# A change to a kernel

A Trainium2 kernel in raw Bass. Each change is traced through the code before it is run; then its result is given, and at the end why.

## The inputs

From the reference program:

~~~python
D_MODEL = 1024
BATCH = 1
SEQ = 1024
DEPTH = 1
DEC_BATCH = 1
DEC_SEQ = 32
PAST_LEN = 512
CHUNK = 64
N_META = 16
Q_BLOCK = 128
META_PAD = Q_BLOCK - N_META
RET_HEADS = 4
RET_QK_DIM = D_MODEL // 8
RET_V_DIM = D_MODEL // 4
RET_QK_W = RET_HEADS * RET_QK_DIM
RET_V_W = RET_HEADS * RET_V_DIM
FOX_HEADS = 8
FOX_DIM = D_MODEL // 8
FOX_W = FOX_HEADS * FOX_DIM
D_FF = 4 * D_MODEL
ROPE_BASE = 10000.0
EPS = 1e-6
NEG_INF = -1e30
IN_SIZES = (RET_QK_W, RET_QK_W, RET_V_W, RET_V_W, FOX_W, FOX_W, FOX_W, FOX_HEADS, D_MODEL, D_MODEL)
IN_W = 2 * RET_QK_W + 2 * RET_V_W + 3 * FOX_W + FOX_HEADS + 2 * D_MODEL
kernel_name = "hybrid_retention_fox_stream_step"
_drawn_inputs = setup_inputs
def setup_inputs(seed: int = 0) -> dict:
    key = jax.random.key(seed)
    ks = jax.random.split(key, 20)
    nrm = jax.random.normal
    x_prompt = nrm(ks[0], (BATCH, SEQ, D_MODEL), jnp.float32)
    x_sample = nrm(ks[1], (DEC_BATCH, DEC_SEQ, D_MODEL), jnp.float32)
    state_ret = 0.3 * nrm(ks[2], (DEPTH, DEC_BATCH, RET_HEADS, RET_QK_DIM, RET_V_DIM), jnp.float32)
    cache_fox_k = nrm(ks[3], (DEPTH, DEC_BATCH, PAST_LEN, FOX_HEADS, FOX_DIM), jnp.float32)
    cache_fox_v = nrm(ks[4], (DEPTH, DEC_BATCH, PAST_LEN, FOX_HEADS, FOX_DIM), jnp.float32)
    b_forget = jnp.linspace(1.0, 5.0, FOX_HEADS, dtype=jnp.float32)[None, :] + 0.1 * nrm(ks[5], (DEPTH, FOX_HEADS), jnp.float32)
    cache_fox_logf = jax.nn.log_sigmoid(
        b_forget[:, None, None, :] + 0.5 * nrm(ks[6], (DEPTH, DEC_BATCH, PAST_LEN, FOX_HEADS), jnp.float32))
    meta_tokens = nrm(ks[7], (N_META, D_MODEL), jnp.float32)
    norm1_g = 1.0 + 0.02 * nrm(ks[8], (DEPTH, D_MODEL), jnp.float32)
    w_in = nrm(ks[9], (DEPTH, D_MODEL, IN_W), jnp.float32) * D_MODEL ** -0.5
    q_norm_g = 1.0 + 0.02 * nrm(ks[10], (DEPTH, FOX_DIM), jnp.float32)
    k_norm_g = 1.0 + 0.02 * nrm(ks[11], (DEPTH, FOX_DIM), jnp.float32)
    ret_gn_g = 1.0 + 0.02 * nrm(ks[12], (DEPTH, RET_V_W), jnp.float32)
    w_ret_out = nrm(ks[13], (DEPTH, RET_V_W, D_MODEL), jnp.float32) * RET_V_W ** -0.5
    w_fox_out = nrm(ks[14], (DEPTH, FOX_W, D_MODEL), jnp.float32) * FOX_W ** -0.5
    w_o = nrm(ks[15], (DEPTH, D_MODEL, D_MODEL), jnp.float32) * D_MODEL ** -0.5
    norm2_g = 1.0 + 0.02 * nrm(ks[16], (DEPTH, D_MODEL), jnp.float32)
    w_ff1 = nrm(ks[17], (DEPTH, D_MODEL, D_FF), jnp.float32) * D_MODEL ** -0.5
    w_ff2 = nrm(ks[18], (DEPTH, D_FF, D_MODEL), jnp.float32) * D_FF ** -0.5
    return {"x_prompt": x_prompt, "x_sample": x_sample, "state_ret": state_ret,
            "cache_fox_k": cache_fox_k, "cache_fox_v": cache_fox_v, "cache_fox_logf": cache_fox_logf,
            "meta_tokens": meta_tokens, "norm1_g": norm1_g, "w_in": w_in, "b_forget": b_forget,
            "q_norm_g": q_norm_g, "k_norm_g": k_norm_g, "ret_gn_g": ret_gn_g,
            "w_ret_out": w_ret_out, "w_fox_out": w_fox_out, "w_o": w_o, "norm2_g": norm2_g,
            "w_ff1": w_ff1, "w_ff2": w_ff2}
def setup_inputs(seed=0):
    import zlib
    import numpy as np
    out = dict(_drawn_inputs(seed))
    spreads = {}
    factors = {'q_norm_g': 186.898, 'ret_gn_g': 22.17, 'norm2_g': 9.279}
    for name, (base, spread) in spreads.items():
        noise = np.random.default_rng([zlib.crc32(name.encode()), seed]).standard_normal(out[name].shape)
        drawn = base * np.exp(spread * noise) if base else spread * noise
        out[name] = __import__('jax').numpy.asarray(drawn.astype(out[name].dtype))
    for name, factor in factors.items():
        out[name] = (out[name] * factor).astype(out[name].dtype)
    return out
~~~

## The kernel

This version passes the check below. Parts that the changes do not touch are left out, as marked.

~~~python
from contextlib import ExitStack
import concourse.bass as bass
from concourse import mybir
F32 = mybir.dt.float32
F32R = mybir.dt.float32r
ALU = mybir.AluOpType
ACT = mybir.ActivationFunctionType
AX = mybir.AxisListType
P = 128
D = 1024
KC = D // P
SEQ = 1024
NT = SEQ // P
NS = 32
NM = 16
NPAST = 512
# ... lines 17 to 23 stand in the diff
RV = 256
EPS = 1e-6
SCALE = float(P) ** -0.5
NEG = -1e30
W_RQ, W_RV, W_RG, W_FQ, W_FK, W_FV, W_FF, W_GA, W_GB = 0, 1024, 2048, 3072, 4096, 5120, 6144, 6152, 7176
UNIT = 1024
NB = 2
MB = 6
def hybrid_step(nc, x_prompt, x_sample, state_ret, cache_k, cache_v, cache_logf, meta, norm1_g, w_in,
# ... lines 33 to 36 left out
    def sb(name, shape, dt=F32, stack=ctx):
        return stack.enter_context(nc.sbuf_tensor(name, shape, dt))
    def sem(name):
        return ctx.enter_context(nc.semaphore(name))
    def wait(eng, s, value):
        if not isinstance(value, int) or value > 0:
            eng.wait_ge(s, value)
# ... lines 44 to 49 left out
    win = w_in.rearrange("l (k p) n -> p (l k) n", p=P)
# ... lines 51 to 59 left out
    pk = p_k.rearrange("l b t h d -> (l b t) (h d)")
    pv = p_v.rearrange("l b t h d -> (l b t) (h d)")
    plf = p_logf.rearrange("l b t h -> (l b t) h")
    sk = s_k.rearrange("l b t h d -> (l b t) (h d)")
    sv = s_v.rearrange("l b t h d -> (l b t) (h d)")
    slf = s_logf.rearrange("l b t h -> (l b t) h")
    def dram(name, shape, dt=F32):
        return nc.dram_tensor(name, shape, dt, kind="Internal").ap()
    pq = dram("q_rows", (NM + SEQ, D))
    sq = dram("q_rows_sample", (NS, D))
    prv = dram("rv_rows", (NM + SEQ, D))
    srv = dram("rv_rows_sample", (NS, D))
    rot = dram("rotated", (8, P, TALL))
    gates = dram("gates", (3 * KC, P, TOUT))
# ... lines 74 to 87 stand in the diff
    mx = sb("neg_max", [P, 2])
    lsum = sb("row_sum", [P, 2])
    linv = sb("row_sum_inv", [P, 2])
    bfT = sb("b_forget_col", [FH, 1])
# ... lines 92 to 104 stand in the diff
        ("probs", [P, 2, SEQ + NM], F32), ("fqT", [P, TOUT], F32), ("probsT", [P, NT + 1, P], F32),
        ("fkcT", [P, NPAST], F32), ("rot_tmp", [P, 2, 2, 360], F32), ("fkT", [P, SEQ + NM + NS], F32),
        ("fq_rows", [P, NT, P], F32), ("few_rows", [P, P], F32), ("fk_rows", [P, NT, P], F32),
        ("fk_rows_c", [P, NC, P], F32),
        ("negc_rows", [P, SEQ + NM + NPAST + NS], F32), ("fv_rows", [P, NT, P], F32), ("fv_rows_m", [P, P], F32), ("fv_rows_s", [P, P], F32),
        ("fv_rows_c", [P, NC, P], F32),
        ("fox_stage", [P, TOUT], F32), ("ret_loads", [P, 3848], F32), ("negc_masked", [P, TOUT], F32)])
    (_, mT, state, sTd, kd, qg, rvrow, rvm, rvs, yraw, bns, rgT, _, s0s, rqT, rkT, dec) = arena([
        ("stage_kept", [P, 2, TALL], F32), ("merged_T", [P, KC, TOUT], F32), ("ret_state", [P, RV], F32),
        ("scores_T", [P, 2, P], F32), ("k_decayed", [P, 2, P], F32), ("q_decayed", [P, 2, P], F32),
        ("rv_rows_sb", [P, NT, RV], F32), ("rv_rows_m", [NM, RV], F32), ("rv_rows_s", [NS, RV], F32),
        ("y_raw", [P, NQ, RV], F32), ("bn_stats", [P, NQ, 8], F32), ("ret_gate_T", [P, 2, TOUT], F32),
        ("attention_end", [P, 312], F32), ("sample_state", [P, RV], F32), ("rqT", [P, TALL], F32),
        ("rkT", [P, TALL], F32), ("decay", [P, 264], F32)])
    _, _, _, araw0, _, araw1 = arena([
        ("stage_kept2", [P, 2, TALL], F32), ("merged_T_kept", [P, KC, TOUT], F32), ("ret_state_kept", [P, RV], F32),
        ("ret_out_back0", [P, 3, TOUT], F32), ("x_again_kept", [P, 5216], F32), ("ret_out_back1", [P, 3, TOUT], F32)])
    _, _, yT, xrow, ssq, mtmp = arena([
# ... lines 123 to 125 left out
    _, rt, _, hsq = arena([("to_roots", [P, 19040], F32), ("roots", [P, 6, 352], F32), ("sums_kept", [P, TOUT], F32),
                           ("h_squares", [P, 2, 352], F32)])
    _, yout = arena([("to_y_rows", [P, 19040], F32), ("y_rows", [P, 2, D], F32)])
# ... lines 129 to 131 left out
    pt = ctx.enter_context(nc.psum_tensor("ps_turn", [P, 2, 512], F32))
    with ExitStack() as narrow:
        pd = narrow.enter_context(nc.psum_tensor("ps_dense", [P, NB, 512], F32))
        ps = narrow.enter_context(nc.psum_tensor("ps_scores", [P, 3 * 512], F32))
        po = narrow.enter_context(nc.psum_tensor("ps_out", [P, 512], F32))
    pm = ctx.enter_context(nc.psum_tensor("ps_mlp", [P, MB, 512], F32))
# ... lines 138 to 143 stand in the diff
    pad_ok = sem("pad_zeroed")
    x_in = [sem(f"x_landed{i}") for i in range(NQ)]
    dch = sem("dve_chain")
    a_ssq = sem("ssq_ready")
    a_root = sem("root_ready")
# ... lines 149 to 151 left out
    a_hi = sem("act_hi_ready")
    a_lo = sem("act_lo_ready")
    T3 = [(0, 358), (358, 358), (716, 356)]
    O3 = [(0, 352), (352, 352), (704, 352)]
    class At:
        def __init__(self, first, step=0, i=None):
            self.first, self.step, self.i = first, step, i
        def __add__(self, k):
            return At(self.first + k, self.step, self.i)
        def __sub__(self, k):
            return self + (-k)
        def mod(self, m):
            assert self.i is None or self.step % m == 0
            return self.first % m
        def times(self, m, plus=0):
            return At(self.first * m + plus, self.step * m, self.i).v
# ... lines 168 to 177 stand in the diff
    U_WO, N_WO = U_RET + 8, N_RET + 24
    U_MLP, N_MLP = U_WO + 8, N_WO + 24
# ... lines 180 to 183 left out
    ST_STRIP = 48
    ST_TURN = ST_STRIP * STRIPS
    ST_GB = ST_TURN + 64 * FH
    ST_RET = ST_GB + 16 * 8
    def wide(n):
# ... lines 189 to 196 stand in the diff
        sp.dma_start(raw[:, u.mod(2), :].rearrange("p (k m) -> p k m", k=k), src).then_inc(w_in_s[u.mod(2)], 16)
# ... lines 198 to 213 stand in the diff
            lhs, rhs = ((b, hi), (a, lo), (a, hi))[x % 3]
            mm = nc.tensor.matmul(bank(n)[:, 0:w], lhs[:, k, m0:m0 + P], rhs[:, k, c:c + w],
                                  start=(x == 0), stop=(x == 3 * kc - 1))
        if part == parts - 1:
# ... lines 218 to 232 stand in the diff
        chain[0] = chain[0] + 1
        dve.wait_ge(dch, chain[0].v)
    def root_end(dve, w, scale, chain, c0=0):
        v, r, rr, e, t, o = (stat[:, x, c0:c0 + w] for x in (1, 2, 3, 4, 6, 5))
        link(dve, nc.vector.reciprocal(rr, r), chain)
        link(dve, nc.vector.tensor_tensor(e, rr, rr, ALU.mult), chain)
        link(dve, nc.vector.tensor_tensor(t, e, v, ALU.mult), chain)
        link(dve, nc.vector.tensor_scalar(e, t, -0.5, 1.5, ALU.mult, ALU.add), chain)
        link(dve, nc.vector.scalar_tensor_tensor(o, rr, scale, e, ALU.mult, ALU.mult), chain)
    def turn_rows_pe(pe, rows_ap, i, a_base, norm_base):
        pe.wait_ge(v_norm, norm_base + i + 1)
        for g in range(2):
            wait(pe, a_lo, a_base + max(2 * i + g - 1, 0))
            for c in range(4):
                mm = nc.tensor.transpose(pt[:, g, c * P:c * P + P],
# ... lines 248 to 253 left out
    def resplit_lo(dve, j, src, base):
        c, w = O3[j]
        for k in range(KC):
            dve.wait_ge(a_hi, base + KC * j + k + 1)
            nc.vector.tensor_tensor(xl[:, k, c:c + w], src[k][:, c:c + w], xh[:, k, c:c + w], ALU.subtract).then_inc(a_lo, 1)
        if j == 2:
            dve.wait_ge(a_lo, base + 3 * KC)
# ... lines 261 to 265 left out
    m_rows = [mT[:, k, :] for k in range(KC)]
# ... lines 267 to 281 stand in the diff
            out.append((-1, q, len(out) % 2))
# ... lines 283 to 301 left out
    NKEY = SEQ + NM
# ... lines 303 to 318 left out
    S_ROWS = slice(P - NS, P)
# ... lines 320 to 331 left out
    CH = [(TOUT, NM)] + [(i * P, P) for i in range(NT)] + [(SEQ, NS)]
# ... lines 333 to 336 left out
    RT_GROUPS.append((None, [(0, NT, P), (1, NT, P)]))
# ... lines 338 to 344 stand in the diff
    unit_v = sem("rotated_ready")
# ... lines 346 to 349 left out
    lf_st = sem("logf_stored")
# ... lines 351 to 353 left out
    s_read = sem("scores_read")
# ... lines 355 to 388 left out
    def _(sp):
        sp.dma_start(ident[:], c_ident).then_inc(const_in, 16)
        def load_xrows(i):
            sp.dma_start(xt[:, i, :], xp[i * P:(i + 1) * P, :]).then_inc(x_in[i], 16)
        for i in range(3):
            load_xrows(i)
        sp.dma_start(g1[:], norm1_g[0].partition_broadcast(P)).then_inc(const_in, 16)
        sp.dma_start(maskf[:], c_mask).then_inc(const_in, 16)
# ... lines 397 to 425 stand in the diff
                             (krow[:], pk[NM:, hc].rearrange("(i p) d -> p i d", p=P)), (mix[64:64 + NM, :], pk[0:NM, hc]),
                             (mix[32:32 + NS, :], sk[:, hc]), (kcrow[:], ck[:, hc].rearrange("(i p) d -> p i d", p=P))):
                sp.dma_start(dst, src).then_inc(ld_qk, 16)
        def load_v(h):
            hc = bass.ds(h.times(P), P)
            for dst, src in ((vrow[:], pv[NM:, hc].rearrange("(i p) d -> p i d", p=P)), (vmrow[0:NM, :], pv[0:NM, hc]),
                             (vsrow[0:NS, :], sv[:, hc]), (vcrow[:], cv[:, hc].rearrange("(i p) d -> p i d", p=P))):
                sp.dma_start(dst, src).then_inc(ld_v, 16)
            row = negc[bass.ds(h.v, 1), :].rearrange("a n -> (a n)")
            sp.dma_start(ncr[:], row.partition_broadcast(P)).then_inc(ld_n, 16)
# ... lines 436 to 448 stand in the diff
            turn_unit(h + 1, 0)
# ... lines 450 to 558 left out
        sp.wait_ge(lf_st, 64)
        sp.wait_ge(stored, ST_RET)
# ... lines 561 to 596 stand in the diff
            for b in range(2):
                h = At(b, 2, i)
                pool.wait_ge(unit_v, h.times(1, 1))
                pool.dma_start(row_of(rot, h), stage[:, b, :]).then_inc(stored, 16)
                pool.wait_ge(stored, h.times(64, ST_TURN + 16))
                pool.wait_ge(bank_free, h.times(9, N_TURN + 6))
                pool.dma_start(row_of(gates, h, 3, 0), stage[:, 1 - b, 0:TOUT]).then_inc(stored, 16)
                pool.wait_ge(stored, h.times(64, ST_TURN + 32))
                pool.wait_ge(o_read, h.times(9, O0 + 9))
                pool.dma_start(row_of(foxT, h), fst[:]).then_inc(stored, 16)
                pool.wait_ge(stored, h.times(64, ST_TURN + 48))
# ... lines 608 to 632 left out
        for half in range(2):
            with pool.Fori(0, 2) as i:
                ret_head(At(2 * half, 1, i), half == 0)
    @block.tensor
    def _(pe):
# ... lines 638 to 656 stand in the diff
                mm = nc.tensor.transpose(pt[0:FH, 0, c * P:c * P + P], crow[:, c, :], ident[:])
            mm.then_inc(t_done[0], 1)
            pe.wait_ge(lf_ok, 1)
            for i in range(NQ):
# ... lines 661 to 673 stand in the diff
            pe.wait_ge(t_read[bank], h.times(PER_BANK[bank], T_READ0[bank] + nth(g)))
            if j < 0:
                for src, c, n in turn_prologue(blocks)[0]:
                    mm = nc.tensor.transpose(pt[:, bank, c:c + n], src, ident[0:n, 0:n])
            else:
                for x, b in enumerate(blocks):
                    p = prob[:, j % 2, prob_col(j, b):prob_col(j, b) + P]
                    if j == NT:
                        mm = nc.tensor.matmul(pt[:, bank, x * NS:x * NS + NS], p, ident[:, S_ROWS], start=True, stop=True)
                    else:
                        mm = nc.tensor.transpose(pt[:, bank, x * P:x * P + P], p, ident[:])
# ... lines 685 to 874 left out
        def turn_y(i):
# ... lines 876 to 879 left out
            for g in range(2):
                wait(pe, (y_rd, y_ra)[g], i)
                for c in range(4):
                    mm = nc.tensor.transpose(pt[:, g, c * P:c * P + P], yT[:, 4 * g + c, t], ident[:])
# ... lines 884 to 899 left out
    def _(act):
        def square1(i):
            act.wait_ge(x_in[i], 16 if i < NT else 32)
            wait(act, a_ssq, i - 1)
            nc.scalar.activation(xsq[:, i % 2, :], xt[:, i, :], ACT.Square, accum_out=stat[:, 0, i:i + 1]).then_inc(a_ssq, 1)
# ... lines 905 to 933 stand in the diff
            act.wait_ge(e_done, 1)
            nc.scalar.activation(lfc[:, 1, :], lfc[:, 0, :], ACT.Ln, bias=1.0).then_inc(lf_e, 1)
        def logf_rows():
# ... lines 937 to 970 stand in the diff
            nc.scalar.activation(prob[m, j % 2, 0:n], prob[m, j % 2, 0:n], ACT.Exp, bias=mx[m, j % 2:j % 2 + 1],
                                 accum_out=lsum[m, j % 2:j % 2 + 1]).then_inc(e_done, 1)
        def reads(h, gs):
            for g in gs:
                if GROUPS[g][2] == 1:
                    act.wait_ge(t_done[1], h.times(PER_BANK[1], T_ATT[1] + nth(g) + 1))
                    read_group(lambda o, i_: nc.scalar.copy(o, i_), g).then_inc(t_read[1], 1)
        def turn_split(h, x):
            split_hi(act, At(U_TURN + 3 * h.first + x, 3 * h.step, h.i),
                     At(N_TURN + 9 * h.first + 3 * x - 6, 9 * h.step, h.i))
        with act.Fori(0, FH // 2) as i:
            for b in range(2):
                h = At(b, 2, i)
                reads(h, range(6))
# ... lines 985 to 991 left out
        def open_gate(x, i=None, step=0):
            act.wait_ge(g_in[x % 2], At(16 * (x // 2 + 1), 8 * step, i).v)
# ... lines 994 to 1110 left out
    def _(dve):
        ch = [At(0)]
        dve.wait_ge(const_in, 48)
        def norm1_batch(b):
# ... lines 1115 to 1117 left out
            dve.wait_ge(a_root, b + 1)
            root_end(dve, 3, 1.0, ch, 3 * b)
        def norm_row(i, src, dst, gain, t_base):
# ... lines 1121 to 1123 left out
            nc.vector.scalar_tensor_tensor(dst[:, i % 2, :], src[:, i, :], stat[:, 5, i:i + 1], gain[:],
                                           ALU.mult, ALU.mult).then_inc(v_norm, 1)
        def forget_read(j):
            c, w = T3[j]
# ... lines 1128 to 1156 stand in the diff
            dve.wait_ge(small_in, 80)
            dve.wait_ge(lf_e, 1)
            link(dve, nc.vector.memset(lfc[:, 0, :], 1.0), ch)
            nc.vector.scalar_tensor_tensor(lf[:], lf[:], 0.0, lfc[:, 1, :], ALU.min, ALU.subtract).then_inc(lf_ok, 1)
# ... lines 1161 to 1163 left out
            nc.vector.tensor_copy(cst[:, NKEY:NKEY + NPAST], pt[0:FH, 0, :]).then_inc(t_read[0], 1)
            dve.wait_ge(t_read[0], 1)
            nc.vector.tensor_tensor_scan(cst[:, 0:NM], one[:, 0:NM], lf[:, TOUT:TALL], 0.0, ALU.mult, ALU.add).then_inc(o_read, 1)
            dve.wait_ge(o_read, 1)
# ... lines 1168 to 1199 stand in the diff
                dve.wait_ge(t_done[1], NQ + 1)
                dve.wait_ge(a_ssq, NQ)
# ... lines 1202 to 1218 stand in the diff
                dve.wait_ge(ld_n, h.times(16, 16))
                blocks = [P, NT, P]
                nc.vector.tensor_tensor(ncm[:, 0:SEQ].rearrange("p (b w) -> p b w", w=P),
                                        ncr[:, NM:NKEY].rearrange("p (b w) -> p b w", w=P),
# ... lines 1223 to 1251 left out
        def turn_read(h, t):
# ... lines 1253 to 1260 left out
            if x:
                nc.vector.tensor_copy(stage[:, slot, c:c + w], z).then_inc(bank_free, 1)
# ... lines 1263 to 1265 left out
            nc.vector.tensor_tensor(tmp[0:64, 1, 0:w], z[64:P], sinT[64:P, c:c + w], ALU.mult)
            nc.vector.tensor_tensor(tmp[64:P, 1, 0:w], z[0:64], sinT[0:64, c:c + w], ALU.mult).then_inc(bank_free, 1)
            dve.wait_ge(bank_free, (n + 1).v)
            ins = nc.vector.tensor_tensor(stage[:, slot, c:c + w], tmp[:, 0, 0:w], tmp[:, 1, 0:w], ALU.add)
            if j == 2:
                ins.then_inc(unit_v, 1)
        c0 = ch[0]
        with dve.Fori(0, FH // 2) as i:
            for b in range(2):
                h = At(b, 2, i)
                ch[0] = At(c0.first + 10 * b, 20, i)
                reads(h, range(3))
# ... lines 1278 to 1296 left out
        ch[0] = At(c0.first + 10 * FH)
# ... lines 1298 to 1331 left out
        def ret_head(r, fox):
# ... lines 1333 to 1361 left out
            ret_bd(r, NCH - 1)
# ... lines 1363 to 1369 stand in the diff
                m = P if i < NT else NS
                ins = nc.vector.tensor_scalar(yraw[0:m, i, :], yraw[0:m, i, :], bns[0:m, i, 6:7], stat[0:m, 5, i:i + 1],
                                              ALU.subtract, ALU.mult)
            ins.then_inc(r_n, 1)
# ... lines 1374 to 1376 left out
            for q, (e, tiles) in enumerate(RT_GROUPS):
                dve.wait_ge(r_t, r.times(5, q + 1))
                gain = lambda ee: gnT[:, bass.ds(r.times(2, ee), 1)]
                if e is not None:
                    t0 = tiles[0][1] * P
                    ins = nc.vector.scalar_tensor_tensor(rgT[:, e, t0:t0 + 512], pt[:, q % 2, :], gain(e),
                                                         rgT[:, e, t0:t0 + 512], ALU.mult, ALU.mult)
                else:
                    for ee in range(2):
                        ins = nc.vector.scalar_tensor_tensor(rgT[:, ee, SEQ:TOUT], pt[:, q % 2, P * ee:P * ee + NS],
# ... lines 1387 to 1543 left out
    cos, sin = np.cos(ang).astype(f).T, np.sin(ang).astype(f).T
    cosT = np.concatenate([cos, cos], 0)
    sinT = np.concatenate([sin, -sin], 0)
# ... lines 1547 to 1576 left out
~~~

## The check

Each version is built for the chip and then run in the instruction-level simulator with its race detector on. The run must end, and the outputs must be finite and agree with the reference within bounds. A version can fail by a data race, a semaphore race, a deadlock, NaN or inf, wrong values, a read of memory that it has not written, or a refusal by the build. The simulator fills memory that was never written with NaN and refuses most reads of bytes that still belong to an earlier tile.

## Change 1, to the kernel above

~~~diff
--- before.py
+++ after.py
@@ -17,7 +17,6 @@
 NC = NPAST // P
 TOUT = SEQ + NS
 TALL = TOUT + NM
-TPAD = (NT + 1) * P
 NQ = NT + 1
 FH = 8
 RH = 4
@@ -74,14 +73,14 @@
     negc = dram("neg_cumsum", (FH, SEQ + NM + NPAST + NS))
     foxT = dram("fox_out_T", (KC, P, TOUT))
     retT = dram("ret_out_T", (KC, P, TOUT))
-    xh = sb("act_hi", [P, KC, TPAD], F32R)
-    xl = sb("act_lo", [P, KC, TPAD], F32R)
+    xh = sb("act_hi", [P, KC, TALL], F32R)
+    xl = sb("act_lo", [P, KC, TALL], F32R)
     raw = sb("w_raw", [P, 2, UNIT])
     wh = sb("w_hi", [P, 4, UNIT], F32R)
     wl = sb("w_lo", [P, 4, UNIT], F32R)
     ident = sb("ident", [P, P])
     maskf = sb("mask", [P, P])
-    stat = sb("stat", [P, 8, 18])
+    stat = sb("stat", [P, 8, 36])
     gnT = sb("gn_gain", [P, KC])
     g2T = sb("norm2_gain", [P, KC])
     ones = sb("ones", [P, P])
@@ -92,13 +91,15 @@
     def arena(sizes):
         with ExitStack() as s:
             return [sb(n, shape, dt, s) for n, shape, dt in sizes]
-    xt, xn, g1, xsq = arena([("x_rows", [P, NQ, D], F32), ("xn_rows", [P, 2, D], F32), ("norm1_bc", [P, D], F32), ("x_squares", [P, 2, D], F32)])
-    lfc, cosT, sinT, gq, gk, cst, crow, lfr, ncum, _, junk, lf, _, rows = arena([
-        ("lf_tmp", [FH, 2, TALL], F32), ("cos", [P, TALL], F32), ("sin", [P, TALL], F32),
-        ("gq_bc", [P, P], F32), ("gk_bc", [P, P], F32), ("cumsum", [FH, TALL + NPAST], F32),
-        ("cache_lf_rows", [P, NC, FH], F32), ("logf_rows", [P, NQ, FH], F32),
-        ("neg_cumsum_sb", [FH, SEQ + NM + NPAST + NS], F32), ("norm1_end", [P, 6520], F32),
-        ("row_squares", [P, 18, P], F32), ("logf_T", [FH, TALL], F32), ("values_end", [P, 208], F32), ("strip_rows", [P, 2, NQ, 256], F32)])
+    xsq, xn, _, xt, g1 = arena([("x_squares", [P, 2, D], F32), ("xn_rows", [P, 2, D], F32), ("rows_even_first", [P, 7208], F32),
+                                ("x_rows", [P, NQ, D], F32), ("norm1_bc", [P, D], F32)])
+    wxh, _, cosT, sinT, rows0, wxl, gq, gk, crow, lfr, _, lfc, cst, junk, lf, _, rows1, xq = arena([
+        ("w_hi_more", [P, 2, UNIT], F32R), ("stage_end", [P, 96], F32), ("cos", [P, TALL], F32), ("sin", [P, TALL], F32),
+        ("rows_even", [P, NQ, 512], F32), ("w_lo_more", [P, 2, UNIT], F32R), ("gq_bc", [P, P], F32), ("gk_bc", [P, P], F32),
+        ("cache_lf_rows", [P, NC, FH], F32), ("logf_rows", [P, NQ, FH], F32), ("to_loads", [P, 296], F32),
+        ("lf_tmp", [FH, 2, TALL], F32), ("cumsum", [FH, SEQ + NM + NPAST + NS], F32), ("row_squares", [P, 2, 4, P], F32),
+        ("logf_T", [FH, TALL], F32), ("loads_end", [P, 240], F32), ("rows_odd", [P, NQ, 512], F32), ("x_last", [P, KC, P], F32R)])
+    rows = (rows0, rows1)
     (stage, _, _, prob, qT, pT, kcT, rtmp, kT, qrow, mix, krow, kcrow, ncr, vrow, vmrow, vsrow, vcrow,
      fst, _, ncm) = arena([
         ("stage", [P, 2, TALL], F32), ("cos_kept", [P, TALL], F32), ("sin_kept", [P, TALL], F32),
@@ -138,6 +139,7 @@
     w_in_s = [sem(f"w_landed{i}") for i in range(2)]
     w_hi_s = sem("w_hi_ready")
     w_lo_s = sem("w_lo_ready")
+    w_free = sem("strip_weights_used")
     mm_done = sem("dense_done")
     bank_free = sem("dense_read")
     const_in = sem("const_landed")
@@ -168,10 +170,10 @@
         @property
         def v(self):
             return self.first if self.i is None else self.i * self.step + self.first
-    STRIPS = 16
-    U_FF, N_FF = 2, NQ
+    STRIPS = 8
+    U_FF, N_FF = 4, NQ
     U_STRIP, N_STRIP = 1, 3
-    U_TURN, N_TURN = U_STRIP + 2 * STRIPS, N_STRIP + NQ * STRIPS
+    U_TURN, N_TURN = U_STRIP + 4 * STRIPS, N_STRIP + NQ * STRIPS
     U_GB, N_GB = U_TURN + 3 * FH, N_TURN + 9 * FH
     U_FOX, N_FOX = U_GB + 8, N_GB + 24
     U_RET, N_RET = U_FOX + 8, N_FOX + 24
@@ -189,8 +191,18 @@
         return n.first >= N_WO
     def bank(n):
         return pm[:, (n - N_WO + NB).mod(MB)] if wide(n) else pd[:, n.mod(NB)]
+    def strip_unit(s, j):
+        return At(U_STRIP + 4 * s + j if s else j)
+    def strip_n(s):
+        return N_STRIP + NQ * s if s else 0
     def ring(u):
-        return 1 + (u.first - U_TURN) % 3 if U_TURN <= u.first < U_GB else u.mod(4)
+        if u.first < U_TURN:
+            return (0, 2, 3, 1, 4, 5)[u.first % 6]
+        return 1 + (u.first - U_TURN) % 3 if u.first < U_GB else u.mod(4)
+    def slot_hi(x):
+        return wh[:, x, :] if x < 4 else wxh[:, x - 4, :]
+    def slot_lo(x):
+        return wl[:, x, :] if x < 4 else wxl[:, x - 4, :]
     def load_unit(sp, u, src):
         wait(sp, w_lo_s, (u - 1).v)
         k = src.shape[1]
@@ -198,16 +210,20 @@
     def split_hi(act, u, n):
         act.wait_ge(w_in_s[u.mod(2)], At(u.first // 2, u.step // 2, u.i).times(16, 16))
         wait(act, mm_done, n.v)
-        nc.scalar.copy(wh[:, ring(u), :], raw[:, u.mod(2), :]).then_inc(w_hi_s, 1)
+        nc.scalar.copy(slot_hi(ring(u)), raw[:, u.mod(2), :]).then_inc(w_hi_s, 1)
+    def split_hi_early(act, u, uses):
+        act.wait_ge(w_in_s[u.mod(2)], u.first // 2 * 16 + 16)
+        act.wait_ge(w_free, uses)
+        nc.scalar.copy(slot_hi(ring(u)), raw[:, u.mod(2), :]).then_inc(w_hi_s, 1)
     def split_lo(dve, u):
         dve.wait_ge(w_hi_s, (u + 1).v)
-        nc.vector.tensor_tensor(wl[:, ring(u), :], raw[:, u.mod(2), :], wh[:, ring(u), :],
+        nc.vector.tensor_tensor(slot_lo(ring(u)), raw[:, u.mod(2), :], slot_hi(ring(u)),
                                 ALU.subtract).then_inc(w_lo_s, 1)
     def turned_piece(pe, n, us, c, w, part, hi=xh, lo=xl, kc=KC, m0=0, parts=3):
         if part == 0:
             wait(pe, bank_free, (n - ((MB if wide(n) else NB) - 1)).v)
         width = UNIT // kc
-        a, b = (x[:, us, :].rearrange("p (k m) -> p k m", m=width) for x in (wh, wl))
+        a, b = (x.rearrange("p (k m) -> p k m", m=width) for x in (slot_hi(us), slot_lo(us)))
         each = 3 * kc // parts
         for x in range(part * each, (part + 1) * each):
             k = x // 3
@@ -218,15 +234,21 @@
             mm.then_inc(mm_done, 1)
     def turned_step(pe, n, us, c, w, **kw):
         turned_piece(pe, n, us, c, w, 0, parts=1, **kw)
-    def strip_step(pe, n, u, i):
-        wait(pe, bank_free, (n - 1).v)
+    def strip_step(pe, s, i):
+        n = At(strip_n(s) + i)
+        wait(pe, bank_free, n.first - 1)
+        out = pd[:, n.mod(NB), :]
         for k in range(KC):
-            us = (u + k // 4).mod(4)
-            a, b = (x[:, us, 256 * (k % 4):256 * (k % 4) + 256] for x in (wh, wl))
+            u = strip_unit(s, k // 2)
+            if i == 0 and k % 2 == 0:
+                pe.wait_ge(w_lo_s, u.first + 1)
+            a, b = (x(ring(u))[:, 512 * (k % 2):512 * (k % 2) + 512] for x in (slot_hi, slot_lo))
             t = slice(i * P, i * P + P)
-            for q, (lhs, rhs) in enumerate(((xh, b), (xl, a), (xh, a))):
-                mm = nc.tensor.matmul(pd[:, n.mod(NB), 0:256], lhs[:, k, t], rhs,
-                                      start=(k == 0 and q == 0), stop=(k == KC - 1 and q == 2))
+            pairs = ((xq[:, k, :], b), (xq[:, k, :], a)) if i == NT else ((xh[:, k, t], b), (xl[:, k, t], a), (xh[:, k, t], a))
+            for q, (lhs, rhs) in enumerate(pairs):
+                mm = nc.tensor.matmul(out, lhs, rhs, start=(k == 0 and q == 0), stop=(k == KC - 1 and q == len(pairs) - 1))
+            if i == NT and k in (1, 3, 5):
+                mm.then_inc(w_free, 1)
         mm.then_inc(mm_done, 1)
     def link(dve, ins, chain):
         ins.then_inc(dch, 1)
@@ -267,15 +289,26 @@
     ret_rows = [(araw0, araw1)[k // 3][:, k % 3, :] for k in range(6)] + [rgT[:, e, :] for e in range(2)]
     def act_cols(x, i, g):
         return x[:, 4 * g:4 * g + 4, i * P:i * P + P]
+    LAST = NS + NM
     def turn_rows_act(act, i, t_base):
         for g in range(2):
             act.wait_ge(t_done[g], t_base[g] + i + 1)
-            nc.scalar.copy(act_cols(xh, i, g), pt[:, g, :].rearrange("p (c t) -> p c t", c=4)).then_inc(a_hi, 1)
+            z = pt[:, g, :].rearrange("p (c t) -> p c t", c=4)
+            if i < NT:
+                nc.scalar.copy(act_cols(xh, i, g), z).then_inc(a_hi, 1)
+                continue
+            nc.scalar.copy(xh[:, 4 * g:4 * g + 4, SEQ:], z[:, :, 0:LAST])
+            nc.scalar.copy(xq[:, 4 * g:4 * g + 4, 0:64], z[:, :, 0:64]).then_inc(a_hi, 1)
     def turn_rows_dve(dve, i, h_base):
         for g in range(2):
             dve.wait_ge(a_hi, h_base + 2 * i + g + 1)
-            nc.vector.tensor_tensor(act_cols(xl, i, g), pt[:, g, :].rearrange("p (c t) -> p c t", c=4),
-                                    act_cols(xh, i, g), ALU.subtract).then_inc(a_lo, 1)
+            z = pt[:, g, :].rearrange("p (c t) -> p c t", c=4)
+            if i < NT:
+                nc.vector.tensor_tensor(act_cols(xl, i, g), z, act_cols(xh, i, g), ALU.subtract).then_inc(a_lo, 1)
+                continue
+            ks = slice(4 * g, 4 * g + 4)
+            nc.vector.tensor_tensor(xl[:, ks, SEQ:], z[:, :, 0:LAST], xh[:, ks, SEQ:], ALU.subtract)
+            nc.vector.tensor_tensor(xq[:, ks, 64:P], z[:, :, 0:64], xq[:, ks, 0:64], ALU.subtract).then_inc(a_lo, 1)
     def att_groups():
         out = []
         for q in range(6):
@@ -338,7 +371,7 @@
     bf_in = sem("b_forget_landed")
     small_in = sem("small_landed")
     ms_ok = sem("mean_square_ready")
-    ssq2 = sem("strip_ssq")
+    sq_s = sem("strip_squares")
     ssq_v = sem("strip_mean_square")
     strip_ok = sem("strip_ready")
     stored = sem("stored")
@@ -397,29 +430,26 @@
         for i in range(3, 6):
             load_xrows(i)
         for j in range(2):
-            load_unit(sp, At(j), win[:, 4 * j:4 * j + 4, W_FQ:W_FQ + 256])
+            load_unit(sp, At(j), win[:, 2 * j:2 * j + 2, W_FQ:W_FQ + 512])
         for i in range(6, NT):
             load_xrows(i)
         sp.wait_ge(pad_ok, 1)
         sp.dma_start(xt[0:NS, NT, :], xs).then_inc(x_in[NT], 16)
         sp.dma_start(xt[NS:NS + NM, NT, :], meta).then_inc(x_in[NT], 16)
         cols = [W_FQ, W_FK, W_FV, W_RV]
-        def strip_units(u, c):
-            for j in range(2):
-                load_unit(sp, u + j, win[:, 4 * j:4 * j + 4, c])
+        def strip_units(s, js=range(4)):
+            c = cols[s // 2] + 512 * (s % 2)
+            for j in js:
+                load_unit(sp, strip_unit(s, j), win[:, 2 * j:2 * j + 2, c:c + 512])
+        strip_units(0, (2, 3))
         load_unit(sp, At(U_FF), win[:, :, W_FF:W_FF + P])
         sp.dma_start(bfT[:], b_forget.rearrange("a h -> h a")).then_inc(bf_in, 16)
-        strip_units(At(U_STRIP + 2), slice(W_FQ + 256, W_FQ + 512))
         sp.wait_ge(a_lo, A_NORM1)
         for dst, src in ((crow[:], clf.rearrange("(c p) h -> p c h", p=P)), (gq[:], q_norm_g[0].partition_broadcast(P)),
                          (gk[:], k_norm_g[0].partition_broadcast(P)), (cosT[:], c_cos), (sinT[:], c_sin)):
             sp.dma_start(dst, src).then_inc(small_in, 16)
-        for s in range(2, 4):
-            strip_units(At(U_STRIP + 2 * s), slice(W_FQ + 256 * s, W_FQ + 256 * s + 256))
-        for kind in range(1, 4):
-            with sp.Fori(0, 2) as i:
-                for s in range(2):
-                    strip_units(At(U_STRIP + 8 * kind + 2 * s, 4, i), bass.ds(i * 512 + (cols[kind] + 256 * s), 256))
+        for s in range(1, STRIPS):
+            strip_units(s)
         def load_qk(h):
             hc = bass.ds(h.times(P), P)
             for dst, src in ((qrow[:], pq[NM:, hc].rearrange("(i p) d -> p i d", p=P)), (mix[0:NS, :], sq[:, hc]),
@@ -436,13 +466,13 @@
         def turn_unit(h, q):
             load_unit(sp, At(U_TURN + 3 * h.first + q, 3 * h.step, h.i),
                       win[:, :, bass.ds(h.times(P, (W_RQ, W_RG, W_GA)[q]), P)])
-        sp.wait_ge(stored, 8 * ST_STRIP)
+        sp.wait_ge(stored, 4 * ST_STRIP)
         sp.wait_ge(lf_st, 64)
         sp.wait_ge(few_ok, 1)
         load_qk(At(0))
         turn_unit(At(0), 0)
         turn_unit(At(0), 1)
-        sp.wait_ge(stored, 12 * ST_STRIP)
+        sp.wait_ge(stored, 6 * ST_STRIP)
         load_v(At(0))
         turn_unit(At(0), 2)
         def next_head(h):
@@ -561,36 +591,33 @@
         sp.wait_ge(r_sto, RH * 64)
     @block.gpsimd
     def _(pool):
+        nc.gpsimd.memset(stat[:, 0, :], 1.0)
         nc.gpsimd.memset(xt[:, NT, :], 0.0).then_inc(pad_ok, 1)
         nc.gpsimd.memset(ones[:], 1.0).then_inc(ones_ok, 1)
-        def store_strip(s, prompt, sample, c, normed, n=None):
+        def store_strip(s, prompt, sample, normed):
+            c = slice(512 * (s % 2), 512 * (s % 2) + 512)
             if normed:
-                pool.wait_ge(strip_ok, (s + 1).v)
+                pool.wait_ge(strip_ok, s + 1)
             else:
-                pool.wait_ge(bank_free, (n + NQ).v)
-            src = rows[:, s.mod(2)]
+                pool.wait_ge(bank_free, strip_n(s) + NQ)
+            src = rows[s % 2]
             pool.dma_start(prompt[NM:, c].rearrange("(i p) d -> p i d", p=P), src[:, 0:NT, :]).then_inc(stored, 16)
-            pool.wait_ge(stored, s.times(ST_STRIP, 16))
+            pool.wait_ge(stored, ST_STRIP * s + 16)
             pool.dma_start(sample[:, c], src[0:NS, NT, :]).then_inc(stored, 16)
-            pool.dma_start(prompt[0:NM, c], src[NS:NS + NM, NT, :]).then_inc(stored, 16)
-            pool.wait_ge(stored, s.times(ST_STRIP, ST_STRIP))
+            pool.dma_start(prompt[0:NM, c], src[NS:LAST, NT, :]).then_inc(stored, 16)
+            pool.wait_ge(stored, ST_STRIP * s + ST_STRIP)
         def store_logf():
             pool.wait_ge(s_read, 1)
-            pool.dma_start(negc, ncum[:]).then_inc(lf_st, 16)
+            pool.dma_start(negc, cst[:]).then_inc(lf_st, 16)
             pool.wait_ge(lf_r, 1)
             pool.dma_start(plf[NM:, :].rearrange("(i p) h -> p i h", p=P), lfr[:, 0:NT, :]).then_inc(lf_st, 16)
             pool.dma_start(slf, lfr[0:NS, NT, :]).then_inc(lf_st, 16)
             pool.dma_start(plf[0:NM, :], lfr[NS:NS + NM, NT, :]).then_inc(lf_st, 16)
             pool.wait_ge(lf_st, 64)
-        for s in range(4):
-            store_strip(At(s), pq, sq, slice(256 * s, 256 * s + 256), True)
+        for s in range(STRIPS):
+            store_strip(s, *((pq, sq), (pk, sk), (pv, sv), (prv, srv))[s // 2], s < 4)
             if s == 0:
                 store_logf()
-        for kind, (p_rows, s_rows) in ((1, (pk, sk)), (2, (pv, sv)), (3, (prv, srv))):
-            with pool.Fori(0, 2) as i:
-                for s in range(2):
-                    store_strip(At(4 * kind + s, 2, i), p_rows, s_rows, bass.ds(i * 512 + 256 * s, 256), kind == 1,
-                                At(N_STRIP + NQ * (4 * kind + s), 2 * NQ, i))
         def row_of(x, h, m=1, k=0):
             return x[bass.ds(h.times(m, k), 1)].rearrange("a p n -> (a p) n")
         with pool.Fori(0, FH // 2) as i:
@@ -638,19 +665,14 @@
         pe.wait_ge(const_in, 48)
         for i in range(4):
             turn_rows_pe(pe, xn, i, 0, 0)
-        pe.wait_ge(w_lo_s, 2)
         for i in range(NQ):
             if i + 4 < NQ:
                 turn_rows_pe(pe, xn, i + 4, 0, 0)
             pe.wait_ge(a_lo, 2 * i + 2)
-            strip_step(pe, At(i), At(0), i)
+            strip_step(pe, 0, i)
         pe.wait_ge(w_lo_s, U_FF + 1)
         for j, (c, w) in enumerate(T3):
-            turned_step(pe, At(N_FF + j), U_FF % 4, c, w)
-        def strip(u, n):
-            pe.wait_ge(w_lo_s, (u + 2).v)
-            for i in range(NQ):
-                strip_step(pe, n + i, u, i)
+            turned_step(pe, At(N_FF + j), ring(At(U_FF)), c, w)
         def logf_turns():
             pe.wait_ge(small_in, 80)
             for c in range(NC):
@@ -661,13 +683,11 @@
                 w = P if i < NT else NS + NM
                 mm = nc.tensor.transpose(pt[0:w, 1, FH * i:FH * i + FH], lf[:, i * P:i * P + w], ident[0:FH, 0:FH])
             mm.then_inc(t_done[1], 1)
-        for s in range(1, 4):
-            strip(At(U_STRIP + 2 * s), At(N_STRIP + NQ * s))
+        for s in range(1, STRIPS):
+            for i in range(NQ):
+                strip_step(pe, s, i)
             if s == 1:
                 logf_turns()
-        for kind in range(1, 4):
-            for s in range(4):
-                strip(At(U_STRIP + 8 * kind + 2 * s), At(N_STRIP + NQ * (4 * kind + s)))
         T_READ0 = (1, 1)
         def tgroup(h, g):
             j, blocks, bank = GROUPS[g]
@@ -905,29 +925,46 @@
         def root1(b):
             act.wait_ge(ms_ok, b + 1)
             nc.scalar.activation(stat[:, 2, 3 * b:3 * b + 3], stat[:, 1, 3 * b:3 * b + 3], ACT.Sqrt).then_inc(a_root, 1)
+        def head_squares(s, tiles):
+            for i in tiles:
+                m = P if i < NT else LAST
+                act.wait_ge(bank_free, strip_n(s) + i + 1)
+                wait(act, sq_s, NQ * s + i - 1)
+                for e in range(4):
+                    ins = nc.scalar.activation(junk[0:m, i % 2, e, :], rows[s % 2][0:m, i, e * P:e * P + P], ACT.Square,
+                                               accum_out=stat[0:m, 0, 4 * i + e:4 * i + e + 1])
+                ins.then_inc(sq_s, 1)
+        act.wait_ge(pad_ok, 1)
         for i in range(3):
             square1(i)
         root1(0)
         square1(3)
         turn_rows_act(act, 0, (0, 0))
+        for j in range(2):
+            split_hi(act, At(j), At(0))
         square1(4)
         turn_rows_act(act, 1, (0, 0))
         square1(5)
+        split_hi(act, At(2), At(0))
         root1(1)
-        square1(6)
         turn_rows_act(act, 2, (0, 0))
-        split_hi(act, At(0), At(0))
-        split_hi(act, At(1), At(0))
-        square1(7)
+        split_hi(act, At(3), At(0))
         turn_rows_act(act, 3, (0, 0))
-        square1(8)
+        for i in range(6, NQ):
+            square1(i)
         turn_rows_act(act, 4, (0, 0))
         root1(2)
         for i in range(5, NQ):
             turn_rows_act(act, i, (0, 0))
+        act.wait_ge(a_ssq, NQ)
         split_hi(act, At(U_FF), At(0))
-        split_hi(act, At(U_STRIP + 2), At(0))
-        split_hi(act, At(U_STRIP + 3), At(N_FF))
+        head_squares(0, range(0, 4))
+        split_hi(act, strip_unit(1, 0), At(0))
+        head_squares(0, range(4, NT))
+        for j in (1, 2):
+            split_hi_early(act, strip_unit(1, j), j)
+        split_hi(act, strip_unit(1, 3), At(NQ))
+        head_squares(0, range(NT, NQ))
         def log_gates():
             act.wait_ge(lf_raw, 1)
             nc.scalar.activation(lfc[:, 0, :], lfc[:, 1, :], ACT.Exp, scale=-1.0).then_inc(e_done, 1)
@@ -937,34 +974,30 @@
             act.wait_ge(t_done[1], NQ + 1)
             nc.scalar.copy(lfr[:, 0:NT, :], pt[:, 1, 0:NT * FH].rearrange("p (i h) -> p i h", h=FH)).then_inc(t_read[1], 1)
             nc.scalar.copy(lfr[0:NS + NM, NT, :], pt[0:NS + NM, 1, NT * FH:NQ * FH]).then_inc(lf_r, 1)
-        def strip(s, root, squares):
-            u, n = At(U_STRIP + 2 * s.first, 2 * s.step, s.i), At(N_STRIP + NQ * s.first, NQ * s.step, s.i)
-            for j in range(2):
-                split_hi(act, u + 2 + j, n)
-            if root:
-                act.wait_ge(ssq_v, s.v)
+        def strip(s):
+            squares = s < 4
+            if s + 1 < STRIPS:
+                for j in range(2):
+                    split_hi(act, strip_unit(s + 1, j), At(strip_n(s)))
+            else:
+                split_hi(act, At(U_TURN), At(strip_n(s)))
+            if s <= 4:
+                act.wait_ge(ssq_v, s)
                 nc.scalar.activation(stat[:, 2, :], stat[:, 1, :], ACT.Sqrt).then_inc(a_root, 1)
             if squares:
-                head_squares(s, n)
-        def head_squares(s, n):
-            for i in range(NQ):
-                act.wait_ge(bank_free, (n + i + 1).v)
-                for e in range(2):
-                    ins = nc.scalar.activation(junk[:, 2 * i + e, :], rows[:, s.mod(2), i, e * P:e * P + P], ACT.Square,
-                                               accum_out=stat[:, 0, 2 * i + e:2 * i + e + 1])
-            ins.then_inc(ssq2, 1)
-        head_squares(At(0), At(0))
+                head_squares(s, range(0, NT - 1))
+            if s + 1 < STRIPS:
+                for j in (2, 3):
+                    split_hi_early(act, strip_unit(s + 1, j), 3 * s + j - 1)
+            else:
+                split_hi_early(act, At(U_TURN + 1), 3 * s + 3)
+            if squares:
+                head_squares(s, range(NT - 1, NQ))
         log_gates()
-        strip(At(1), True, True)
+        strip(1)
         logf_rows()
-        with act.Fori(0, 3) as i:
-            for s in range(2):
-                strip(At(2 + s, 2, i), True, True)
-        strip(At(8), True, False)
-        strip(At(9), False, False)
-        with act.Fori(0, 3) as i:
-            for s in range(2):
-                strip(At(10 + s, 2, i), False, False)
+        for s in range(2, STRIPS):
+            strip(s)
         def exps(h, j):
             act.wait_ge(m_done, h.times(9, j + 1))
             m, n = att_shape(j)
@@ -1128,29 +1161,42 @@
             dve.wait_ge(bf_in, 16)
             dve.wait_ge(mm_done, N_FF + j + 1)
             nc.vector.tensor_scalar(lf[:, c:c + w], pd[0:FH, (N_FF + j) % NB, 0:w], bfT[:, 0:1], None, ALU.add).then_inc(bank_free, 1)
-        def strip_read(s, n, i):
-            dve.wait_ge(mm_done, (n + i + 1).v)
-            nc.vector.tensor_copy(rows[:, s.mod(2), i, :], pd[:, (n + i).mod(NB), 0:256]).then_inc(bank_free, 1)
+        def strip_read(s, i):
+            n = strip_n(s) + i
+            dve.wait_ge(mm_done, n + 1)
+            z, r = pd[:, n % NB, :], rows[s % 2]
+            if i < NT:
+                nc.vector.tensor_copy(r[:, i, :], z).then_inc(bank_free, 1)
+                return
+            link(dve, nc.vector.tensor_copy(r[0:LAST, i, :], z[64:64 + LAST]), ch)
+            nc.vector.tensor_tensor(r[0:LAST, i, :], r[0:LAST, i, :], z[0:LAST], ALU.add).then_inc(bank_free, 1)
         for i in range(NQ):
             if i % 3 == 0:
                 norm1_batch(i // 3)
             norm_row(i, xt, xn, g1, (0, 0))
             if i:
                 turn_rows_dve(dve, i - 1, 0)
-            if i == 3:
+            if i == 1:
                 split_lo(dve, At(0))
                 split_lo(dve, At(1))
-            if i >= 5:
-                strip_read(At(0), At(0), i - 5)
+            if i in (2, 3):
+                split_lo(dve, At(i))
+            if i >= 6:
+                strip_read(0, i - 6)
         turn_rows_dve(dve, NQ - 1, 0)
-        for i in range(4, NQ):
-            strip_read(At(0), At(0), i)
-            if i in (6, 7):
-                split_lo(dve, At(i - 4))
-        forget_read(0)
-        split_lo(dve, At(U_STRIP + 3))
-        forget_read(1)
-        forget_read(2)
+        for i in range(3, NQ):
+            strip_read(0, i)
+            if i == 3:
+                dve.wait_ge(a_ssq, NQ)
+                split_lo(dve, At(U_FF))
+            if i == 4:
+                split_lo(dve, strip_unit(1, 0))
+            if i == 7:
+                for j in (1, 2):
+                    split_lo(dve, strip_unit(1, j))
+        split_lo(dve, strip_unit(1, 3))
+        for j in range(3):
+            forget_read(j)
         dve.wait_ge(bank_free, N_FF + 3)
         nc.vector.scalar_tensor_tensor(lfc[:, 1, :], lf[:], -1.0, lf[:], ALU.mult, ALU.max).then_inc(lf_raw, 1)
         def logf_rest():
@@ -1168,32 +1214,42 @@
             link(dve, nc.vector.tensor_tensor_scan(cst[:, NM:NKEY], one[:, 0:SEQ], lf[:, 0:SEQ], cst[:, NM - 1:NM], ALU.mult, ALU.add), ch)
             link(dve, nc.vector.tensor_tensor_scan(cst[:, NKEY:NKEY + NPAST], one[:, 0:NPAST], cst[:, NKEY:NKEY + NPAST], 0.0, ALU.mult, ALU.add), ch)
             link(dve, nc.vector.tensor_tensor_scan(cst[:, NKEY + NPAST:], one[:, 0:NS], lf[:, SEQ:TOUT], cst[:, NKEY + NPAST - 1:NKEY + NPAST], ALU.mult, ALU.add), ch)
-            nc.vector.tensor_scalar(ncum[:], cst[:], -1.0, None, ALU.mult).then_inc(s_read, 1)
-        def strip(s, gain=None, scale=None):
-            u, n = At(U_STRIP + 2 * s.first, 2 * s.step, s.i), At(N_STRIP + NQ * s.first, NQ * s.step, s.i)
+            nc.vector.tensor_scalar(cst[:], cst[:], -1.0, None, ALU.mult).then_inc(s_read, 1)
+        def strip(s):
+            gain, scale = ((gq, SCALE), (gk, 1.0))[s > 2] if s <= 4 else (None, None)
             for i in range(NQ):
-                if i == 0:
-                    wait(dve, stored, s.times(ST_STRIP, -ST_STRIP) if s.i is not None or s.first > 1 else 0)
-                strip_read(s, n, i)
-                if i in (4, 5):
-                    split_lo(dve, u + (i - 2))
+                if i == 0 and s > 1:
+                    dve.wait_ge(stored, ST_STRIP * (s - 1))
+                if i == NQ - 1:
+                    if s + 1 < STRIPS:
+                        for j in (2, 3):
+                            split_lo(dve, strip_unit(s + 1, j))
+                    else:
+                        split_lo(dve, At(U_TURN + 1))
+                strip_read(s, i)
+                if i in (5, 6):
+                    if s + 1 < STRIPS:
+                        split_lo(dve, strip_unit(s + 1, i - 5))
+                    elif i == 5:
+                        split_lo(dve, At(U_TURN))
                 if gain is None:
                     continue
                 if i == 0:
-                    dve.wait_ge(ssq2, s.v)
+                    dve.wait_ge(sq_s, NQ * s)
                     nc.vector.tensor_scalar(stat[:, 1, :], stat[:, 0, :], 1.0 / P, EPS, ALU.mult, ALU.add).then_inc(ssq_v, 1)
                 if i == 1:
-                    dve.wait_ge(a_root, (s + 3).v)
-                    root_end(dve, 18, scale, ch)
+                    dve.wait_ge(a_root, s + 3)
+                    root_end(dve, 36, scale, ch)
                 if 1 <= i <= 3:
                     for x in range(3 * i - 3, 3 * i):
-                        for e in range(2):
-                            r = rows[:, 1 - s.mod(2), x, e * P:e * P + P]
-                            ins = nc.vector.scalar_tensor_tensor(r, r, stat[:, 5, 2 * x + e:2 * x + e + 1], gain[:], ALU.mult, ALU.mult)
+                        m = P if x < NT else LAST
+                        for e in range(4):
+                            r = rows[1 - s % 2][0:m, x, e * P:e * P + P]
+                            ins = nc.vector.scalar_tensor_tensor(r, r, stat[0:m, 5, 4 * x + e:4 * x + e + 1], gain[0:m], ALU.mult, ALU.mult)
                 if i == 3:
                     ins.then_inc(strip_ok, 1)
-        for s in range(1, 5):
-            strip(At(s), gq, SCALE)
+        for s in range(1, STRIPS):
+            strip(s)
             if s == 1:
                 logf_rest()
             if s == 2:
@@ -1202,17 +1258,6 @@
                 for tile in (mix, vmrow, vsrow):
                     ins = nc.vector.memset(tile[:], 0.0)
                 ins.then_inc(few_ok, 1)
-        c0 = ch[0]
-        with dve.Fori(0, 2) as i:
-            ch[0] = At(c0.first, 10, i)
-            for s in range(2):
-                strip(At(5 + s, 2, i), gk, 1.0)
-            assert ch[0].first == c0.first + 10
-        ch[0] = At(c0.first + 20)
-        strip(At(9))
-        with dve.Fori(0, 3) as i:
-            for s in range(2):
-                strip(At(10 + s, 2, i))
         def maxes(h, j):
             m, n = att_shape(j)
             if j == 0:
@@ -1363,7 +1408,7 @@
             read(6)
             nc.vector.tensor_scalar(stat[:, 1, 0:NQ], bns[:, :, 7], 1.0, EPS, ALU.mult, ALU.add).then_inc(r_v, 1)
             split(4)
-            dve.wait_ge(a_root, r.times(1, 12))
+            dve.wait_ge(a_root, r.times(1, 8))
             root_end(dve, NQ, 1.0, ch)
             read(7)
             for i in range(NQ):
~~~

### Trace

1. Hunks in order.
 - `TPAD` goes; `xh`, `xl` shrink to `TALL`=1072 columns; `stat` grows from 18 to 36 columns.
 - Arenas: `rows` splits into `rows_even`, `rows_odd`; `wxh`, `wxl`, `xq` are new; `ncum` goes and `cst` is negated in place.
 - Semaphores `w_free` and `sq_s` are new; `ssq2` goes.
 - 8 strips of 512 columns, 4 units each; a six-slot ring before `U_TURN`.
 - `strip_step` packs the last tile as hi in columns 0..63 and lo in 64..127 of `xq`.
 - SP, Pool, ACT and DVE strip loops are unrolled; the qk and v loads wait on `4*ST_STRIP` and `6*ST_STRIP`; the ret wait on `a_root` goes from 12 to 8.

2. Counters. `U_TURN` = 1+32 = 33, as before (1+2*16). `N_TURN` = 3+72 = 75, before 147, both odd, so bank parity holds. `ST_TURN` = 384. `a_root`: 3 from norm1, 4 from strips 1..4, then r+1, so 8 at r=0 is right.

3. Can a ring slot be overwritten while PE reads it? Units 0..8 take slots 0,2,3,1,4,5,0,2,3. Unit 6 reuses unit 0 and waits `w_free`>=1, raised in strip 0's tile 8 after k=1. Unit 7 waits 2. Unit 8 reuses unit 2 and waits `mm_done`>=9. For strip s+1, units 4s+5 and 4s+6 reuse strip s-1's j=2,3 (s=1: unit 3 and the forget unit) and wait `mm_done`>=`strip_n(s)`; units 4s+7 and 4s+8 reuse strip s's j=0,1 and wait 3s+1 and 3s+2. `U_TURN+1` goes to slot 2, last used by unit 31 (strip 7, j=2), and waits 24 = 3*7+3. Matmuls complete in order, as the Trainium skill's TensorE page on the engine queue states, so each count means what it says. Closed.

4. Deadlock at the start? `split_lo(0)`, `split_lo(1)` come at DVE i=1, after ACT's `turn_rows_act(act, 0, ...)` and two splits. Unit 2's load needs `w_lo_s`>=1, so `split_hi(2)` precedes `root1(1)` without waiting on DVE's i=3. `strip_step(0, 0)` needs `w_lo_s`>=4, reached at i=3. Strip 0 tile 2 needs `bank_free`>=1, given at DVE i=6 by `strip_read(0, 0)`; PE has already turned row 6 by then. No cycle.

5. Deadlock in a middle strip, s=1: at i=8 DVE takes `split_lo` of units 11 and 12 before reading tile 8. ACT reaches them after `head_squares(1, range(0, 7))`, which needs tiles 0..6 read. PE tile 8 is n=20 and needs `bank_free`>=19, seven reads past 12. Loads 11 and 12 need `w_lo_s`>=10 and 11, given at i=5 and i=6. Runs through. For s=7, `U_TURN+1` needs `w_free`>=24, raised in the same tile 8; it also runs.

6. Never-written data? The memset of `stat[:, 0, :]` to 1.0 supplies partitions 48..127 of the last four columns; ACT waits `pad_ok` on the next Pool memset, and each core takes its share in order. `xq` columns 0..63 come from `z[:, :, 0:64]`, whose rows past 48 are the zeroed pad. `z[64:112]` copied to partitions 0..47 has a single input; the following add has one PSUM input and is ordered by `link`. Values add up to hi·w + lo·w.

7. `stat` and `junk`: ACT's next `head_squares` follows `ssq_v`>=s, after DVE has read `stat[:, 0, :]`; each tile waits for the previous `sq_s`. Normalising waits `sq_s`>=9s. Closed.

8. Arena 2 in words: `w_hi_more` 0..2048, `cos` 2144, `sin` 3216, `rows_even` 4288..8896, `w_lo_more` 8896..10944, `gq`/`gk` to 11200, `crow`, `lfr` to 11304, `lf_tmp` 11600..13744, `cumsum` to 15328, `row_squares` to 16352, `logf_T` to 17424, `rows_odd` 17664..22272, `x_last` to 23296. Against arena 1: `x_squares` 0..2048, `xn_rows` to 4096, `x_rows` 11304..20520, `norm1_bc` to 21544. `wxh` follows `act.wait_ge(a_ssq, NQ)`; `lf` follows DVE's same wait; `cos` follows `a_lo`. These are ordered.

9. Against arena 3: `probs` 4288..6368, `fqT` 6368..7424, `probsT` to 8576, `fkcT` to 9088, `rot_tmp` to 10528, `fkT` to 11600, `fq_rows` 11600 to `fk_rows_c` end 14288, `negc_rows` to 15872, values to 17664, `fox_stage` to 18720, `negc_masked` 22568..23624. The qk loads cover `lf_tmp` and part of `cumsum`: `lf_st`>=64 and stored strips close them. `load_v` at 288 covers `junk`. `ncm` over `xq` comes after DVE's read of strip 7. DVE's memsets of `mix`, `vmrow`, `vsrow` follow the chained scans and `t_done[1]`.

10. `rows_even` remains: is strip 6's store ordered before `fqT` is written? Old `rows` lay at 17920..22528, clear of 4288..8896. Now strip 6 is the last user of `rows_even`. Pool waits `bank_free`>=`strip_n(6)+NQ` = 66, then issues the large DMA reading tiles 0..7 on all 128 partitions. Its end is seen by `stored`>=304 (and 336 for the strip), a wait on Pool alone. DVE's strip 7 waits `stored`>=288, which covers strips 0..5. SP's waits are 192 for `load_qk` and 288 for `load_v`.

11. The writers of `fqT`: ACT's head loop opens with `reads(h, range(6))`, whose only printed wait is `t_done[1]`, then copies; DVE opens with `reads(h, range(3))`. PE's transposes depend on strip 7's matmuls, `ld_qk` (issued at 192) and `t_read`. None carries strip 6's `stored`. `fqT` word 6368 falls in tile 4 (6336..6848) of strip 6. The DMA usually ends during strip 7's many matmuls, but time is not an order. The head bodies on PE (line 685 on) and DVE's `reads` are left out, so a `stored` wait there cannot be excluded.

12. Weight: ring, counters, squares and packed tile close. The one open place is the strip 6 store against the first head's writes into `fqT` and the other tiles over `rows_even`; every printed wait stops at 288 where 336 would be needed. The forecast is a data race there, with doubt from the omitted lines.

Verdict before the run: it fails with a data race (chance of passing: 45 in 100).

### Result

The version failed with a data race.

~~~text
RaceCondition: Single-core race (core 0)
WRITE(fqT) without proper synchronization with prior op READ(rows_even) that updates stored to 304, but this WRITE only waited on stored >= 288. The prior op is SDMA packets on SWDGE queue 0 (qPoolDynamic) engines 0,1,2,3,4,5,6,7,8,9,10,11,12,13,14,15 (#22 on engine 0).
Prior Instruction I-628 :  PL DMACopy wait:S[dense_read]>=66 out=[dt.float32@rv_rows_set+16384:[[1024, 128], [131072, 8], [1, 512]]] in=[dt.float32@rows_even_set:[[4608, 128], [512, 8], [1, 512]]] queue=qPoolDynamic mode=Copy oob_is_err=True cce_op=AluOpType.bypass single_packet=False ant_dge_precooked=False  update:S[stored]+=16
Current Instruction I-14803 : ACT TensorCopy wait:S[turned1]>=R[Activation_tmp_14800] out=[dt.float32@fqT_set+512:[[1056, 128], [1, 512]]] in=[dt.float32@ps_turn_set+512:[[1024, 128], [1, 512]]]  update:S[turn_read1]++1
~~~

## Trying a fix

Steps 10 and 11 found it: `READ(rows_even)` is strip 6's large store, complete at 304, and `WRITE(fqT)` is ACT's first-head copy, covered only to 288. ACT and DVE must wait first; `ST_TURN` also covers strip 7's `rows_odd` under `fox_stage`.

~~~diff
--- before.py
+++ after.py
@@ -1012,4 +1012,5 @@
             split_hi(act, At(U_TURN + 3 * h.first + x, 3 * h.step, h.i),
                      At(N_TURN + 9 * h.first + 3 * x - 6, 9 * h.step, h.i))
+        act.wait_ge(stored, ST_TURN)
         with act.Fori(0, FH // 2) as i:
             for b in range(2):
@@ -1316,4 +1317,5 @@
                 ins.then_inc(unit_v, 1)
         c0 = ch[0]
+        dve.wait_ge(stored, ST_TURN)
         with dve.Fori(0, FH // 2) as i:
             for b in range(2):
~~~

`ST_TURN` is 384, all eight strips' stores. Pool's last store needs `bank_free` 75, given by DVE's strip 7 before its new wait, so no cycle arises. Pool waits for 384 before raising `stored` again, so the count is safe. No space or semaphore total changes. The likely writers over both row buffers are ACT and DVE inside these loops. A second fault later in the heads, in the omitted lines, remains the main doubt. Chance of passing: 77 in 100.

The patched version passed the check.

The run confirms that the reported pair is now ordered; the patched version was not run on a chip. Waiting for `ST_TURN` = 384 cures the fault but orders more than the message asks: 336 already ends strip 6's three stores. It gives up overlap of strip 7's stores with the heads' ACT and DVE work. Whether the DVE line and the `fox_stage` cover are needed rests on left-out lines.

## Why change 1 failed

Moving `rows_even` under the head tiles turned its last store into a read that the next writers must wait for. DVE's strip 7 wait, `ST_STRIP * (s - 1)` = 288, ends strip 5's stores before strip 7 reuses `rows_odd`; no later strip reuses `rows_even` after strip 6, so no such wait covers strip 6's stores. Before the change, `strip_rows` lay at 17920..22528, away from `fqT`.

On a chip, the Trainium skill's DMA page leaves the completion semaphore as the only ordering, so a late store could put head data into `rv_rows`.

The trace in hindsight. The forecast was right. Step 10 decided it, and step 11 named the ACT copies into `fqT`; the reported copy covers words 6880..7392, which fall in tiles 5 and 6 of strip 6.

Step 1 is false in "`strip_step` packs the last tile": `turn_rows_act` and `turn_rows_dve` write `xq`, and `strip_step` only reads it.

Step 7 is false in "each tile waits for the previous `sq_s`": tile i waits `NQ * s + i - 1`, so tiles up to i-2 are done, which fits the two `junk` halves.

Step 12 is false in "every printed wait stops at 288": Pool waits 304 and 336 for strip 6, and 384 for strip 7. The statement holds for the other engines' printed waits before the first head's copies.

Step 11 rested on left-out PE and DVE lines; the failing run settles that none of them supplied the wait for this ACT copy.

To carry over. When a change moves a staging buffer within overlaid arenas, compare the value of its last store's completion semaphore with what each engine that next writes those bytes has waited for, itself or through the engines that it waits on; a wait that protects reuse inside the loop may stop one store short at the loop's end.
